# A change to a kernel

A Trainium2 kernel in Tile. Each change is traced through the code before it is run; then its result is given, and at the end why.

## The inputs

From the reference program:

~~~python
D_MODEL = 1024
BATCH = 1
SEQ = 256
DEPTH = 2
GRID_W = 64
CTX_LEN = 256
D_MIX = D_MODEL
N_MIXERS = 4
D_GROUP = D_MIX // N_MIXERS
D_FF = 2816
N_MOD = 9
EPS = 1e-6
POOL_WINDOWS = (2, 4, 8, 16)
POOL_CH = D_GROUP // len(POOL_WINDOWS)
HY_ORDER = 2
HY_SHORT = 3
HY_BANDS = 16
HY_EMB = 1 + 2 * HY_BANDS
HY_FFN = 64
HY_FILTER_CH = HY_ORDER * 2 * D_GROUP
HY_DECAY_MIN = -math.log(1e-2) / 1.5
HY_DECAY_MAX = -math.log(1e-2) / 0.3
GLA_HEADS = 4
GLA_DK = D_GROUP // 2 // GLA_HEADS
GLA_DV = D_GROUP // GLA_HEADS
GLA_QK = GLA_HEADS * GLA_DK
GLA_LOWRANK = 16
GLA_TAU = 16.0
GLA_CHUNK = 64
CONV_WIDTH = 31
COL_K = 0
COL_V = COL_K + GLA_QK
COL_GF = COL_V + D_GROUP
COL_GB = COL_GF + GLA_LOWRANK
COL_Q = COL_GB + GLA_LOWRANK
COL_R = COL_Q + GLA_QK
COL_POOL = COL_R + D_GROUP
COL_HY = COL_POOL + D_GROUP
COL_CONV = COL_HY + 3 * D_GROUP
P_IN = COL_CONV + 2 * D_GROUP
kernel_name = 'hybrid_prefix_diffusion_block'
~~~

The reference program's inputs, by name, type and shape:

~~~text
x: float32 [1, 256, 1024]
c: float32 [1, 1024]
ctx: float32 [1, 256, 1024]
c_ctx: float32 [1024]
ada_w: float32 [2, 1024, 9216]
ada_b: float32 [2, 9216]
ffn1_norm: float32 [2, 1024]
ffn1_wi: float32 [2, 1024, 5632]
ffn1_wo: float32 [2, 2816, 1024]
mix_norm: float32 [2, 1024]
w_in: float32 [2, 1024, 2336]
w_out: float32 [2, 1024, 1024]
pool_w: float32 [2, 4, 64, 64]
pool_scale: float32 [2, 256]
hy_short_w: float32 [2, 3, 768]
hy_short_b: float32 [2, 768]
hy_w1: float32 [2, 33, 64]
hy_b1: float32 [2, 64]
hy_w2: float32 [2, 64, 64]
hy_b2: float32 [2, 64]
hy_w3: float32 [2, 64, 1024]
hy_deltas: float32 [2, 1024]
hy_bias: float32 [2, 2, 256]
gla_gw_f: float32 [2, 16, 128]
gla_gb_f: float32 [2, 128]
gla_gw_b: float32 [2, 16, 128]
gla_gb_b: float32 [2, 128]
gla_norm: float32 [2, 64]
conv_dw_w: float32 [2, 31, 256]
conv_dw_b: float32 [2, 256]
conv_ln_g: float32 [2, 256]
conv_ln_b: float32 [2, 256]
ffn2_norm: float32 [2, 1024]
ffn2_wi: float32 [2, 1024, 5632]
ffn2_wo: float32 [2, 2816, 1024]
final_norm: float32 [1024]
~~~

## The kernel

This version passes the check below. Parts that the changes do not touch are left out, as marked.

~~~python
import math
from contextlib import ExitStack, contextmanager
import numpy as np
import concourse.bass as bass
import concourse.tile as tile
from concourse import mybir
F32 = mybir.dt.float32
F32R = mybir.dt.float32r
I32 = mybir.dt.int32
U8 = mybir.dt.uint8
AF = mybir.ActivationFunctionType
ALU = mybir.AluOpType
AX = mybir.AxisListType
P = 128
D = 1024
KT = D // P
S = 256
FF = 2816
FT = FF // P
EPS = 1e-6
NMOD = 9
P_IN = 2336
C_K, C_V, C_G, C_Q, C_R, C_POOL, C_HY, C_CONV = 0, 128, 384, 416, 544, 800, 1056, 1824
ORDER, NF, DG = 2, 256, 256
CW = 31
TAU = 16.0
QSCALE = 32.0 ** -0.5
MAGIC = 12582912.0
PRE, LATE = 400, 200
TWO_PI_HI = 6.28125
TWO_PI_LO = 2.0 * math.pi - 6.28125
VECS = [("ada_b", 72), ("ffn1_norm", 8), ("mix_norm", 8), ("ffn2_norm", 8), ("final_norm", 8), ("hy_short_w", 18),
        ("hy_short_b", 6), ("pool_scale", 2), ("conv_ln_g", 2), ("conv_ln_b", 2), ("conv_dw_b", 2), ("conv_dw_w", 62),
        ("gla_gb_f", 1), ("gla_gb_b", 1), ("gla_norm", 1)]
GROUPS = [(C_K, 128), (C_G, 160), (C_V, 256), (C_HY, 256), (C_HY + 256, 256), (C_HY + 512, 256),
          (C_CONV + 256, 256), (C_CONV, 256), (C_R, 256), (C_POOL, 256)]
class Builder:
    def __init__(self, ctx, tc, t, out):
        self.tc, self.nc, self.t, self.out = tc, tc.nc, t, out
        self.uid = 0
        pool = lambda name, bufs, **kw: ctx.enter_context(tc.tile_pool(name=name, bufs=bufs, **kw))
# ... lines 42 to 46 left out
        self.tp = pool("tmp", 6)
        self.rawp = pool("raw", 4)
        self.hip = pool("whi", 2)
        self.lop = pool("wlo", 2)
        self.bigp = pool("big", 2)
        self.accp = pool("acc", 2)
        self.psm = pool("psm", 4, space=bass.MemoryType.PSUM)
        self.psa = pool("psa", 4, space=bass.MemoryType.PSUM)
        self.drp = pool("dram", 1, space=bass.MemoryType.DRAM)
        self.consts()
    def nm(self, s):
        self.uid += 1
        return f"{s}_{self.uid}"
    def const(self, shape, dt=F32, name="c"):
        n = self.nm(name)
        return self.cp.tile(shape, dt, tag=n, name=n)
    def small(self, w, dt=F32, tag="sm16"):
        return self.sm.tile([P, w], dt, tag=tag, name=self.nm(tag))
    def h(self, shape=(P, 512), dt=F32, name="h"):
        return self.hp.tile(list(shape), dt, tag="h", name=self.nm(name))
    def tmp(self, shape=(P, 512), dt=F32, name="tmp"):
        return self.tp.tile(list(shape), dt, tag="tmp", name=self.nm(name))
    def big(self, shape, dt=F32, name="big"):
        return self.bigp.tile(list(shape), dt, tag="big", name=self.nm(name))
    def ps(self, shape=(P, 512)):
        return self.psm.tile(list(shape), F32, tag="psm", name=self.nm("psm"))
    def pa(self, shape=(P, 512)):
        return self.psa.tile(list(shape), F32, tag="psa", name=self.nm("psa"))
    @contextmanager
    def prio(self, delta):
        tc = self.tc
        base = tc.cur_priority
        tc.cur_priority = max(0, base + delta)
        start = tc.cur_priority
        yield
        tc.cur_priority = base + tc.cur_priority - start
    def consts(self):
        nc, t = self.nc, self.t
        self.ident = self.const([P, P], name="ident")
        nc.sync.dma_start(out=self.ident, in_=t["k_ident"])
        self.ones = self.const([P, P], name="ones")
        nc.gpsimd.memset(self.ones, 1.0)
        self.blk2 = self.const([P, 2], name="blk2")
        self.maskf = self.const([P, P], U8, name="maskf")
        self.maskb = self.const([P, P], U8, name="maskb")
        self.tneg = self.const([P, 2], name="tneg")
        self.cvec = self.const([P, KT, 2], name="cvec")
    def late_consts(self):
        nc, t = self.nc, self.t
        nc.gpsimd.dma_start(out=self.blk2, in_=t["k_blk2"])
        nc.gpsimd.dma_start(out=self.tneg, in_=t["k_tneg"])
        for src, dst in (("k_maskf", self.maskf), ("k_maskb", self.maskb)):
            m = self.tmp((P, P))
            nc.gpsimd.dma_start(out=m, in_=t[src])
            nc.vector.tensor_copy(dst, m)
    def split(self, hi, lo, src):
        self.nc.scalar.copy(hi, src)
        self.nc.vector.tensor_tensor(lo, src, hi.bitcast(F32), op=ALU.subtract)
    def mm3(self, ps, ah, al, bh, bl, first, last):
        mm = self.nc.tensor.matmul
        mm(ps, lhsT=ah, rhs=bh, start=first, stop=False)
        mm(ps, lhsT=ah, rhs=bl, start=False, stop=False)
        mm(ps, lhsT=al, rhs=bh, start=False, stop=last)
    def rsqrt(self, src, n, scale):
        nc = self.nc
        v = self.small(n)
        nc.vector.tensor_scalar(v, src, scale, EPS, op0=ALU.mult, op1=ALU.add)
        i1 = self.small(n, I32)
        nc.vector.tensor_single_scalar(i1, v.bitcast(I32), 1, op=ALU.logical_shift_right)
        i2 = self.small(n, I32)
        nc.vector.tensor_scalar(i2, i1, -1.0, float(0x5F3759DF), op0=ALU.mult, op1=ALU.add)
        y = i2.bitcast(F32)
        for _ in range(3):
            a = self.small(n)
            nc.vector.scalar_tensor_tensor(a, y, -0.5, y, op0=ALU.mult, op1=ALU.mult)
            b = self.small(n)
            nc.vector.tensor_tensor(b, a, v, op=ALU.mult)
            y2 = self.small(n)
            nc.vector.scalar_tensor_tensor(y2, b, 1.5, y, op0=ALU.add, op1=ALU.mult)
            y = y2
        return y
    def bcast(self, r, ntile):
        nc = self.nc
        ps = self.pa((P, ntile * P))
        dg = self.tmp((P, ntile, P), name="diag")
        for j in range(ntile):
            nc.vector.tensor_scalar(dg[:, j, :], self.ident, r[:, j:j + 1], None, op0=ALU.mult)
        for j in range(ntile):
            nc.tensor.matmul(ps[:, j * P:(j + 1) * P], lhsT=self.ones, rhs=dg[:, j, :], start=True, stop=True)
        return ps
    def vectors(self):
        nc = self.nc
        n = sum(c for _, c in VECS)
        vt = self.const([P, 2, n], name="vec")
        nc.sync.dma_start(out=vt, in_=self.t["vecs"].rearrange("l p n -> p l n"))
        self.vec = []
        for l in range(2):
            v, at = {}, 0
            for name, c in VECS:
                v[name] = vt[:, l, at:at + c]
                at += c
            self.vec.append(v)
    def ada_init(self):
        nc, t = self.nc, self.t
        craw = self.const([P, KT, 2], name="craw")
        nc.sync.dma_start(out=craw, in_=t["cvec"])
        nc.scalar.activation(self.cvec, craw, AF.Silu)
        self.c4 = self.const([P, KT, 4], F32R, name="c4")
        for v in range(2):
            self.split(self.c4[:, :, 2 * v], self.c4[:, :, 2 * v + 1], self.cvec[:, :, v])
        self.sum4 = self.const([4, 2], name="sum4")
        nc.gpsimd.dma_start(out=self.sum4, in_=t["k_sum4"])
        self.mods = [self.const([P, 2, 72], name="mods") for _ in range(2)]
        self.gs = {}
        self.gate = {}
    def ada_load(self, l, slab, half, pool, eng):
        w = pool.tile([P, 4, 512], F32, tag=pool is self.rawp and "raw" or "big", name=self.nm("adaw"))
        eng.dma_start(out=w, in_=self.t["ada_w"][l, slab][:, half * 4:half * 4 + 4])
        return w
    def ada_pe(self, l, slab, pool):
        nc = self.nc
        ps = self.pa((4, 512))
        for half in range(2):
            w = self.ada_load(l, slab, half, pool, nc.sync)
            wh, wl = self.whl((P, 4, 512))
            self.split(wh, wl, w)
            for k in range(4):
                c4 = self.c4[:, half * 4 + k, :]
                nc.tensor.matmul(ps, lhsT=c4, rhs=wh[:, k, :], start=half == 0 and k == 0, stop=False)
                nc.tensor.matmul(ps, lhsT=c4, rhs=wl[:, k, :], start=False, stop=half == 1 and k == 3)
        row = self.tmp((4, 512), name="row")
        nc.scalar.copy(row, ps)
        pt = self.pa((P, 4, 2))
        for j in range(4):
            nc.tensor.matmul(pt[:, j, :], lhsT=row[:, j * P:(j + 1) * P], rhs=self.sum4, start=True, stop=True)
        for v in range(2):
            nc.vector.tensor_tensor(self.mods[l][:, v, slab * 4:slab * 4 + 4], pt[:, :, v],
                                    self.vec[l]["ada_b"][:, slab * 4:slab * 4 + 4], op=ALU.add)
    def ada_group(self, l, chunks, vecs):
        nc = self.nc
        nv, nsl = len(vecs), 2 * len(chunks)
        red = self.redp(nv, nsl * 16)
        for i in range(nsl):
            slab = chunks[0] * 2 + i
            ws = []
            for half in range(2):
                ws.append(self.ada_load(l, slab, half, self.bigp, nc.sync))
            accs = [self.accp.tile([P, 512], F32, tag="acc", name=self.nm("acc")) for _ in vecs]
            for half in range(2):
                for vi, v in enumerate(vecs):
                    acc = accs[vi]
                    for k in range(4):
                        kk = half * 4 + k
                        sc = self.cvec[:, kk, v:v + 1]
                        if kk == 0:
                            nc.vector.tensor_scalar(acc, ws[half][:, k, :], sc, None, op0=ALU.mult)
                        else:
                            nc.vector.scalar_tensor_tensor(acc, ws[half][:, k, :], sc, acc, op0=ALU.mult, op1=ALU.add)
                    if half == 1:
                        tr = self.tmp(name="acct")
                        nc.vector.transpose(tr, acc)
                        nc.vector.tensor_reduce(red[:, vi, i * 16:i * 16 + 16], tr.rearrange("p (c q) -> p c q", q=32),
                                                axis=AX.X, op=ALU.add)
                    yield
        nt = nsl * 4
        ps = self.pa((P, nv, nt))
        sel = self.tmp((P, 4, P), name="sel")
        nc.gpsimd.dma_start(out=sel, in_=self.t["k_sel"].rearrange("p (q m) -> p q m", q=4))
        rv = red.rearrange("p v (n q) -> p q v n", q=4)
        for q in range(4):
            nc.tensor.matmul(ps, lhsT=sel[:, q, :], rhs=rv[:, q], start=q == 0, stop=q == 3)
        c0 = chunks[0] * 8
        for vi, v in enumerate(vecs):
            nc.vector.tensor_tensor(self.mods[l][:, v, c0:c0 + nt], ps[:, vi, :], self.vec[l]["ada_b"][:, c0:c0 + nt], op=ALU.add)
        self.derive(l, chunks, vecs)
        yield
    def redp(self, nv, n):
        nm = self.nm("red")
        return self.sm.tile([P, nv, n], F32, tag="red", name=nm, bufs=2)
    def derive(self, l, chunks, vecs):
        nc = self.nc
        names = {1: "ffn1", 4: "mix", 7: "ffn2"}
        for c in chunks:
            for v in vecs:
                m = self.mods[l][:, v, c * 8:c * 8 + 8]
                if c in names:
                    g = self.const([P, 8], name="gs")
                    nc.vector.scalar_tensor_tensor(g, m, 1.0, self.vec[l][names[c] + "_norm"], op0=ALU.add, op1=ALU.mult)
                    self.gs[l, names[c], v] = g
                elif c in (2, 8):
                    g = self.const([P, 8], name="gt")
                    nc.vector.tensor_scalar(g, m, 0.5, None, op0=ALU.mult)
                    self.gate[l, "ffn1" if c == 2 else "ffn2", v] = g
                elif c == 5:
                    self.gate[l, "mix", v] = m
    def shift(self, l, name, v):
        c = {"ffn1": 0, "mix": 3, "ffn2": 6}[name]
        return self.mods[l][:, v, c * 8:c * 8 + 8]
    def load_x(self):
        self.x = [self.xp.tile([P, 512], F32, tag="x", name=self.nm("x")) for _ in range(KT)]
        for m in range(KT):
            self.nc.sync.dma_start(out=self.x[m], in_=self.t["xt"][m])
            self.sumsq(m, 0, 512)
    def sumsq(self, m, lo, n):
        nc = self.nc
        sq = self.tmp((P, n), name="sq")
        nc.scalar.activation(sq, self.x[m][:, lo:lo + n], AF.Square)
        if m == 0:
            self.ss = [sq]
        elif m < KT - 1:
            nc.vector.tensor_tensor(self.ss[0], self.ss[0], sq, op=ALU.add)
        else:
            self.ss.append((lo, n, sq))
    def rstd(self, lo, n):
        nc = self.nc
        ps = self.pa((P, n // P))
        last, off = next((q, lo - a) for a, c, q in self.ss[1:] if a <= lo and lo + n <= a + c)
        for j in range(n // P):
            a = lo + j * P
            nc.tensor.matmul(ps[:, j:j + 1], lhsT=self.ss[0][:, a:a + P], rhs=self.ones[:, 0:1], start=True, stop=False)
            nc.tensor.matmul(ps[:, j:j + 1], lhsT=last[:, off + j * P:off + j * P + P], rhs=self.ones[:, 0:1], start=False, stop=True)
        return self.rsqrt(ps, n // P, 1.0 / D)
    def norm(self, l, name, T):
        nc = self.nc
        yh = [self.yp.tile([P, T], F32R, tag="y", name=self.nm("yh")) for _ in range(KT)]
        yl = [self.yp.tile([P, T], F32R, tag="y", name=self.nm("yl")) for _ in range(KT)]
        for v in range(T // S):
            rb = self.bcast(self.rstd(v * S, S), S // P)
            s = slice(v * S, v * S + S)
            for k in range(KT):
# ... lines 277 to 279 left out
                sh = self.shift(l, name, v)[:, k:k + 1]
                nc.scalar.activation(yh[k][:, s], a, AF.Identity, bias=sh)
                nc.vector.scalar_tensor_tensor(yl[k][:, s], a, sh, yh[k][:, s].bitcast(F32), op0=ALU.add, op1=ALU.subtract)
        return yh, yl
    def load(self, src):
        raw = self.rawp.tile(list(src.shape), F32, tag="raw", name=self.nm("raw"))
        self.nc.sync.dma_start(out=raw, in_=src)
        return raw
    def whl(self, shape):
        return (self.hip.tile(list(shape), F32R, tag="whi", name=self.nm("whi")),
                self.lop.tile(list(shape), F32R, tag="wlo", name=self.nm("wlo")))
    def project(self, m, wh, wl, act, gate, T, last):
        nc = self.nc
        n = len(act)
        parts = [(v * S, S) for v in range(T // S)] if last and m == KT - 1 else [(0, T)]
        for lo, w in parts:
            ps = self.ps((P, w))
            for i, (k, hi, lw) in enumerate(act):
                self.mm3(ps, wh[:, k], wl[:, k], hi[:, lo:lo + w], lw[:, lo:lo + w], i == 0, i == n - 1)
            for v in range(lo // S, (lo + w) // S):
                s = slice(v * S, v * S + S)
                nc.vector.scalar_tensor_tensor(self.x[m][:, s], ps[:, v * S - lo:v * S - lo + S], gate[v][:, m:m + 1],
                                               self.x[m][:, s], op0=ALU.mult, op1=ALU.add)
            if last:
                self.sumsq(m, lo, w)
    def ffn(self, l, name, T, fill):
        nc = self.nc
        wi, wo = self.t[name + "_wi"][l], self.t[name + "_wo"][l]
        yh, yl = self.norm(l, name, T)
        for half, (f0, f1) in enumerate(((0, 12), (12, 22))):
            hs = []
            for f in range(f0, f1):
                wh, wl = self.whl((P, 2 * KT, P))
                self.split(wh, wl, self.load(wi[f]))
                hh, hl = self.h((P, T), F32R, "hh"), self.h((P, T), F32R, "hl")
                for s in [slice(v * S, v * S + S) for v in range(T // S)] if f == 0 else [slice(0, T)]:
                    n = s.stop - s.start
                    pg, pv = self.ps((P, n)), self.ps((P, n))
                    for k in range(KT):
                        self.mm3(pg, wh[:, k, :], wl[:, k, :], yh[k][:, s], yl[k][:, s], k == 0, k == KT - 1)
                    for k in range(KT):
                        self.mm3(pv, wh[:, KT + k, :], wl[:, KT + k, :], yh[k][:, s], yl[k][:, s], k == 0, k == KT - 1)
                    sg = self.tmp((P, n), name="sg")
                    nc.scalar.activation(sg, pg, AF.Silu)
                    nc.vector.tensor_tensor(sg, pv, sg, op=ALU.mult)
                    self.split(hh[:, s], hl[:, s], sg)
                hs.append((f - f0, hh, hl))
                fill()
            n = f1 - f0
            gate = [self.gate[l, name, v] for v in range(T // S)]
            for m in range(KT):
                wh, wl = self.whl((P, n, P))
                self.split(wh, wl, self.load(wo[m][:, f0:f1]))
                self.project(m, wh, wl, hs, gate, T, half == 1)
                if half == 0 or m < KT - 2:
                    fill()
    def spectra(self, l):
        nc, t = self.nc, self.t
        z = self.tmp((33, NF), name="z")
        nc.gpsimd.dma_start(out=z, in_=t["k_z"])
        wt = self.tmp((64, 130), name="hw")
        nc.gpsimd.dma_start(out=wt, in_=t["hy_mlp"][l])
        cur, k = z, 33
        for j in range(2):
            ps = self.pa((64, NF))
            nc.tensor.matmul(ps, lhsT=wt[:k, 64 * j:64 * j + 64], rhs=cur[:k, :], start=True, stop=True)
            a = self.tmp((64, NF), name="arg")
            nc.vector.tensor_scalar(a, ps, wt[:, 128 + j:129 + j], None, op0=ALU.add)
            q = self.tmp((64, NF), name="quo")
            nc.vector.tensor_scalar(q, a, 1.0 / (2.0 * math.pi), MAGIC, op0=ALU.mult, op1=ALU.add)
            nc.vector.tensor_scalar(q, q, MAGIC, None, op0=ALU.subtract)
            nc.vector.scalar_tensor_tensor(a, q, -TWO_PI_HI, a, op0=ALU.mult, op1=ALU.add)
            nc.vector.scalar_tensor_tensor(a, q, -TWO_PI_LO, a, op0=ALU.mult, op1=ALU.add)
            nc.vector.tensor_scalar(a, a, -math.pi, math.pi, op0=ALU.max, op1=ALU.min)
            nxt = self.tmp((64, NF), name="sin")
            nc.scalar.activation(nxt, a, AF.Sin)
            cur, k = nxt, 64
        ht = []
        w3 = [self.h((64, 512), name="w3") for _ in range(2)]
        dl = [self.h((P, 512), name="dl") for _ in range(2)]
        for o in range(2):
            nc.gpsimd.dma_start(out=w3[o], in_=t["hy_w3"][l][:, o * 512:o * 512 + 512])
            nc.gpsimd.dma_start(out=dl[o], in_=t["hy_deltas"][l:l + 1, o * 512:o * 512 + 512].broadcast_to([P, 512]))
            nc.scalar.activation(dl[o], dl[o], AF.Abs)
        for tt in range(2):
            row = []
            for o in range(2):
                ps = self.pa()
                nc.tensor.matmul(ps, lhsT=cur[:, tt * P:(tt + 1) * P], rhs=w3[o], start=True, stop=True)
                dec = self.tmp(name="dec")
                nc.scalar.activation(dec, dl[o], AF.Exp, scale=self.tneg[:, tt:tt + 1])
                hh = self.h(name="filt")
                nc.vector.tensor_tensor(hh, ps, dec, op=ALU.mult)
                row.append(hh)
            ht.append(row)
        nps = self.pa((P, 2, 256))
        for o in range(2):
            i = 0
            for tt in range(2):
                ab = self.tmp(name="abs")
                nc.scalar.activation(ab, ht[tt][o], AF.Abs)
                for dr in range(2):
                    nc.tensor.matmul(nps[:, o, :], lhsT=self.ones, rhs=ab[:, dr * 256:dr * 256 + 256], start=i == 0, stop=i == 3)
                    i += 1
        rinv = self.tmp((P, 2, 256), name="rinv")
        nc.vector.tensor_scalar(rinv, nps, EPS, None, op0=ALU.add)
        nc.vector.reciprocal(rinv, rinv)
        bias = self.h((P, 512), name="hyb")
        nc.gpsimd.dma_start(out=bias, in_=t["hy_bias"][l].rearrange("a b -> (a b)").unsqueeze(0).broadcast_to([P, 512]))
        eo = [[self.h((P, 2, 256), name="eo") for _ in range(2)] for _ in range(2)]
        for tt in range(2):
            for o in range(2):
                f, b = ht[tt][o][:, 0:256], ht[tt][o][:, 256:512]
                if tt == 0:
                    nc.vector.memset(ht[tt][o][0:1, 256:512], 0.0)
                nc.vector.tensor_tensor(eo[0][tt][:, o, :], f, b, op=ALU.add)
                nc.vector.tensor_tensor(eo[1][tt][:, o, :], f, b, op=ALU.subtract)
        for i, name in enumerate(("k_cos", "k_sin")):
            m = self.h((P, 2, NF), name="dft")
            nc.gpsimd.dma_start(out=m, in_=t[name].rearrange("(a p) f -> p a f", p=P))
            for ft in range(2):
                ps = self.pa((P, 2, 256))
                for tt in range(2):
                    nc.tensor.matmul(ps, lhsT=m[:, tt, ft * P:(ft + 1) * P], rhs=eo[i][tt], start=tt == 0, stop=tt == 1)
                sp = self.tmp((P, 2, 256), name="sp")
                nc.vector.tensor_tensor(sp, ps, rinv, op=ALU.mult)
                if i == 0:
                    nc.vector.tensor_tensor(sp, sp, bias.rearrange("p (o c) -> p o c", o=2), op=ALU.add)
                nc.gpsimd.dma_start(out=self.spec[l][i, ft], in_=sp)
    def mix(self, l, last):
        nc, t = self.nc, self.t
        T = S if last else 2 * S
        nq = T // S
        w = t["w_in"][l]
        vec = self.vec[l]
        yh, yl = self.norm(l, "mix", 2 * S)
        self.mh, self.ml = {}, {}
        def fm(wg, c, n, TT, lo=0):
            wh, wl = wg
            ps = self.ps((P, TT - lo))
            for k in range(KT):
                self.mm3(ps[:n], wh[:, k, c:c + n], wl[:, k, c:c + n], yh[k][:, lo:TT], yl[k][:, lo:TT], k == 0, k == KT - 1)
            return ps
        def group(c0, n):
            at = KT * sum(c for _, c in GROUPS[:GROUPS.index((c0, n))])
            with self.prio(-PRE):
                wh, wl = self.whl((P, KT, n))
                self.split(wh, wl, self.load(w[:, at:at + KT * n].rearrange("p (k n) -> p k n", k=KT)))
            return wh, wl
        def tm(wg, tt):
            ps = self.ps((P, 256))
            s = slice(tt * P, tt * P + P)
            for k in range(KT):
                self.mm3(ps, yh[k][:, s], yl[k][:, s], wg[0][:, k, :], wg[1][:, k, :], k == 0, k == KT - 1)
            return ps
        wk, wgq = group(C_K, P), group(C_G, 32 + P)
        kk, gg, qq = self.h(name="k"), self.h((32, 512), name="g"), self.h((P, T), name="q")
        for v in range(2):
            s = slice(v * S, v * S + S)
            nc.scalar.copy(kk[:, s], fm(wk, 0, P, s.stop, s.start))
            nc.scalar.copy(gg[:, s], fm(wgq, 0, 32, s.stop, s.start)[:32])
        nc.scalar.copy(qq, fm(wgq, 32, P, T))
        wg = group(C_V, 256)
        vv = []
        for tt in range(4):
            if tt % 2 == 0:
                v2 = self.h((P, 2, 256), name="v")
            nc.scalar.copy(v2[:, tt % 2, :], tm(wg, tt))
            vv.append(v2[:, tt % 2, :])
        self.gla(l, kk, gg, qq, vv, nq)
        uc = []
        for g in range(3):
            wg = group(C_HY + g * 256, 256)
            for i in range(2):
# ... lines 454 to 457 left out
                sw = vec["hy_short_w"]
                with self.prio(-PRE):
                    nc.scalar.activation(u, pv, AF.Identity, scale=sw[:, 6 + ch:7 + ch], bias=vec["hy_short_b"][:, ch:ch + 1])
                    nc.vector.scalar_tensor_tensor(u[:, :, 1:S], pv[:, :, 0:S - 1], sw[:, ch:ch + 1], u[:, :, 1:S],
                                                   op0=ALU.mult, op1=ALU.add)
                    nc.vector.scalar_tensor_tensor(u[:, :, 0:S - 1], pv[:, :, 1:S], sw[:, 12 + ch:13 + ch], u[:, :, 0:S - 1],
                                                   op0=ALU.mult, op1=ALU.add)
                uc.append(u.rearrange("p s n -> p (s n)"))
        self.hyena(l, uc, nq)
        wg = group(C_CONV + 256, 256)
        wa = group(C_CONV, 256)
        glu = self.big((P, 2, 2, 288), name="glu")
        nc.gpsimd.memset(glu, 0.0)
        for i in range(2):
            pg = fm(wg, i * P, P, T)
            pv = fm(wa, i * P, P, T)
            th = self.tmp((P, T), name="th")
            with self.prio(-PRE):
                nc.scalar.activation(th, pg, AF.Tanh, scale=0.5)
                nc.vector.scalar_tensor_tensor(glu[:, i, :nq, 15:271], th.rearrange("p (s n) -> p s n", n=S), 1.0,
                                               pv.rearrange("p (s n) -> p s n", n=S), op0=ALU.add, op1=ALU.mult)
        wg = group(C_R, 256)
        for i in range(2):
            r = self.h((P, T), name="r")
            with self.prio(-PRE):
                nc.scalar.activation(r, fm(wg, i * P, P, T), AF.Silu)
            self.rr.append(r)
        self.gla_gate(l, nq)
        wg = group(C_POOL, 256)
        up = []
        for tt in range(T // P):
            ps = tm(wg, tt)
            u = self.h((P, 2, 2, P), name="up")
            with self.prio(-PRE):
                nc.gpsimd.memset(u, 0.0)
                pv = ps.rearrange("p (a b c) -> p a b c", a=2, b=2)
                for b in range(2):
                    nc.scalar.copy(u[:, :, b, 64 * b:64 * b + 64], pv[:, :, b, :])
            up.append(u)
        self.pool(l, up, nq)
        cacc = []
# ... lines 499 to 520 left out
    def mixed(self, k, src):
        T = src.shape[1]
        self.mh[k] = self.yp.tile([P, T], F32R, tag="y", name=self.nm("mh"))
        self.ml[k] = self.yp.tile([P, T], F32R, tag="y", name=self.nm("ml"))
        self.split(self.mh[k], self.ml[k], src)
    def conv_norm(self, l, cacc, nq):
        nc = self.nc
        T = nq * S
# ... lines 529 to 539 left out
        ps = self.pa((P, n))
# ... lines 541 to 548 left out
    def hyena(self, l, uc, nq):
        nc, t = self.nc, self.t
        T = nq * S
        def dftm(name):
            m = self.h((P, 2, NF), name="dft")
            nc.sync.dma_start(out=m, in_=t[name].rearrange("(a p) f -> p a f", p=P))
            return m
        fwd = [dftm("k_cos"), dftm("k_sin")]
        inv = [dftm("k_icos"), dftm("k_isin")]
        sp = [[None] * 2 for _ in range(2)]
# ... lines 559 to 562 left out
        def tok(pair):
            res = []
            for tt in range(2):
                ps = self.pa((P, nq, 2, P))
                for s in range(nq):
                    for c in range(2):
                        nc.tensor.transpose(ps[:, s, c, :], pair[c][:, s * S + tt * P:s * S + tt * P + P], self.ident)
                o = self.h((P, nq, 256), name="tok")
                nc.scalar.copy(o, ps.rearrange("p s c n -> p s (c n)"))
                res.append(o)
            return res
# ... lines 574 to 621 left out
    def pool(self, l, up, nq):
        nc, t = self.nc, self.t
        T = nq * S
# ... lines 625 to 643 left out
    def gla(self, l, kk, gg, qq, vv, nq):
        nc, t = self.nc, self.t
        vec = self.vec[l]
        NC = 8
# ... lines 648 to 699 left out
        before = [dict(), dict()]
        fin = [None, None]
        for seq in (1, 0):
            for d in range(2):
                s = fin[d]
                chunks = range(4) if d == 0 else range(3, -1, -1)
                for ci, c in enumerate(chunks):
                    gc = seq * 4 + c
                    before[d][gc] = s
                    if seq == 0 and ci == 3:
                        break
                    tt, off = gc // 2, 64 * (gc % 2)
                    up = self.pa((P, 256))
                    nc.tensor.matmul(up, lhsT=kdt[d][off:off + 64, tt * P:(tt + 1) * P], rhs=vv[tt][off:off + 64, :],
                                     start=True, stop=True)
                    ns = self.stp(name="st")
                    if s is None:
                        nc.vector.tensor_copy(ns, up)
                    else:
                        nc.vector.scalar_tensor_tensor(ns, s, dec[d][:, gc:gc + 1], up, op0=ALU.mult, op1=ALU.add)
                    s = ns
                fin[d] = s
            if seq == 1 and nq == 1:
                continue
            self.gla_read(seq, ke, qbd, vv, before)
        self.rr = []
    def gla_gate(self, l, nq):
# ... lines 727 to 729 left out
        T = nq * S
        n = T // P
        ss = self.pa((P, 2, n, 2))
        for pair in range(2):
            sq = self.tmp((P, T), name="osq")
            nc.scalar.activation(sq, self.ot[pair][:, :T], AF.Square)
            for j in range(n):
                nc.tensor.matmul(ss[:, pair, j, :], lhsT=sq[:, j * P:(j + 1) * P], rhs=self.blk2, start=True, stop=True)
        r = self.rsqrt(ss.rearrange("p a j h -> p (a j h)"), 4 * n, 1.0 / 64.0)
        for pair in range(2):
            rx = self.tmp((P, 2 * n, 64), name="rx")
            nc.vector.tensor_copy(rx, r[:, pair * 2 * n:(pair + 1) * 2 * n].unsqueeze(2).broadcast_to([P, 2 * n, 64]))
            rxf = rx.rearrange("p a b -> p (a b)")
            rb = self.pa((P, T))
            for j in range(n):
                nc.tensor.matmul(rb[:, j * P:(j + 1) * P], lhsT=rxf[:, j * P:(j + 1) * P], rhs=self.ident, start=True, stop=True)
            o = self.ot[pair][:, :T]
            nc.vector.scalar_tensor_tensor(o, o, vec["gla_norm"], rb, op0=ALU.mult, op1=ALU.mult)
            nc.vector.tensor_tensor(o, o, rr[pair], op=ALU.mult)
            self.mixed(4 + pair, o)
    def stp(self, name):
        return self.sm.tile([P, 256], F32, tag="st", name=self.nm(name), bufs=8)
    def gla_read(self, seq, ke, qbd, vv, before):
        nc = self.nc
        if seq == self.nq - 1:
            self.ot = [self.h((P, self.nq * S), name="ot") for _ in range(2)]
        po = [self.pa((P, 2, S)) for _ in range(2)]
        for cp in range(2):
            tt = seq * 2 + cp
            tok = slice(tt * P, tt * P + P)
            am = []
            for d in range(2):
                pm = self.pa((P, 4, P))
                nc.tensor.matmul(pm, lhsT=ke[d][:, tok], rhs=qbd[d][:, :, tok], start=True, stop=True)
                am.append(self.tmp((P, 4, P), name="am"))
                nc.gpsimd.memset(am[d], 0.0)
                nc.vector.copy_predicated(am[d], (self.maskf, self.maskb)[d].unsqueeze(1).broadcast_to([P, 4, P]), pm)
            a = am[0]
            nc.vector.tensor_tensor(a, am[0], am[1], op=ALU.add)
            for pair in range(2):
                hs = slice(2 * pair, 2 * pair + 2)
                hc = slice(pair * P, pair * P + P)
                terms = [(po[pair][:, :, cp * P:cp * P + P], vv[tt][:, hc], a[:, hs, :])]
                for c in (2 * cp, 2 * cp + 1):
                    gc = seq * 4 + c
                    for d in range(2):
                        if before[d][gc] is not None:
                            terms.append((po[pair][:, :, c * 64:c * 64 + 64], before[d][gc][:, hc],
                                          qbd[d][:, hs, gc * 64:gc * 64 + 64]))
                for i, (dst, lh, rh) in enumerate(terms):
                    nc.tensor.matmul(dst, lhsT=lh, rhs=rh, start=i == 0, stop=i == len(terms) - 1)
        for pair in range(2):
            for h2 in range(2):
                nc.scalar.copy(self.ot[pair][64 * h2:64 * h2 + 64, seq * S:(seq + 1) * S], po[pair][64 * h2:64 * h2 + 64, h2, :])
    def finish(self):
        nc = self.nc
        rb = self.bcast(self.rstd(0, S), 2)
        for k in range(KT):
            o = self.h((P, S), name="fin")
            nc.vector.scalar_tensor_tensor(o, self.x[k][:, :S], self.vec[1]["final_norm"][:, k:k + 1], rb, op0=ALU.mult, op1=ALU.mult)
            nc.sync.dma_start(out=self.out[k], in_=o)
    def run(self):
        self.spec = [self.drp.tile([2, 2, P, 512], F32, tag=f"spec{l}", name=f"spec{l}") for l in range(2)]
        self.vectors()
        self.ada_init()
        self.load_x()
        for slab, pool in ((0, self.rawp), (2, self.rawp), (1, self.bigp), (3, self.rawp)):
            self.ada_pe(0, slab, pool)
        self.derive(0, [0, 1], [0, 1])
        self.late_consts()
        with self.prio(LATE):
            self.spectra(0)
        def filler(per, *groups):
            def units():
                for g in groups:
                    yield from self.ada_group(*g)
            g = units()
            acc = [0.0]
            def fill(n=None):
                acc[0] += per if n is None else n
                while acc[0] >= 1.0:
                    acc[0] -= 1.0
                    with self.prio(LATE):
                        if next(g, "end") == "end":
                            acc[0] = -1e9
            return fill
        two = [0, 1]
        fill = filler(1.2, (0, [2], two), (0, [3, 4, 5], two))
        self.ffn(0, "ffn1", 512, fill)
        fill(1e6)
        self.mix(0, False)
        for slab in range(12, 18):
            self.ada_pe(0, slab, self.rawp)
        self.derive(0, [6, 7, 8], two)
        self.spectra(1)
        fill = filler(1.4, (1, [0, 1, 2], two), (1, [3, 4], two))
        self.ffn(0, "ffn2", 512, fill)
        fill(1e6)
        fill = filler(0.6, (1, [5, 6, 7, 8], [0]))
        self.ffn(1, "ffn1", 512, fill)
        fill(1e6)
        self.mix(1, True)
        self.ffn(1, "ffn2", S, lambda: None)
        self.finish()
def _constants():
    f = np.float32
    k = {}
    k["k_ident"] = np.eye(P, dtype=f)
    sel = np.zeros((P, 4, P), f)
    for q in range(4):
        for pb in range(4):
            for c in range(32):
                sel[pb * 32 + c, q, q * 32 + c] = 1
    k["k_sel"] = sel.reshape(P, 4 * P)
    k["k_sum4"] = np.array([[1, 0], [1, 0], [0, 1], [0, 1]], f)
    blk = np.zeros((P, 2), f)
    blk[:64, 0] = 1
    blk[64:, 1] = 1
    k["k_blk2"] = blk
    j, c = np.arange(P)[:, None], np.arange(P)[None, :]
    same = j // 64 == c // 64
    k["k_maskf"] = ((j <= c) & same).astype(f)
    k["k_maskb"] = ((j >= c) & same).astype(f)
    n = S
    tl = np.linspace(0.0, 1.0, n, dtype=f)
    k["k_tneg"] = np.ascontiguousarray((-tl).reshape(2, P).T)
    wpos = (f(2.0 * math.pi / n) * np.arange(n, dtype=f)).astype(f)
    bands = np.linspace(1e-4, 15, 16, dtype=f)
    ang = (bands[None, :] * wpos[:, None]).astype(f).astype(np.float64)
    k["k_z"] = np.ascontiguousarray(np.concatenate([tl[:, None], np.cos(ang).astype(f), (-np.sin(ang)).astype(f)], 1).T)
    th = 2.0 * math.pi * np.outer(np.arange(n), np.arange(NF) + 0.5) / 512.0
    k["k_cos"] = np.cos(th).astype(f)
    k["k_sin"] = np.sin(th).astype(f)
    k["k_icos"] = np.ascontiguousarray((np.cos(th) / 256.0).astype(f).T)
    k["k_isin"] = np.ascontiguousarray((np.sin(th) / 256.0).astype(f).T)
    def box(m, w):
        pos = np.arange(m)
        lo, hi = np.clip(pos - w // 2, 0, m), np.clip(pos - w // 2 + w, 0, m)
        b = np.zeros((m, m))
        for i in range(m):
            b[i, lo[i]:hi[i]] = 1.0 / (hi[i] - lo[i])
        return b
    pm = np.zeros((2, 4, n, n))
    for i, w in enumerate((2, 4, 8, 16)):
        pm[0, i] = (np.kron(box(4, w), box(64, w)) - np.eye(n)).T
        pm[1, i] = (box(n, w) - np.eye(n)).T
    k["k_pool"] = pm.astype(f)
    return k
def _layout(x, c, ctx, c_ctx, **w):
    con = np.ascontiguousarray
    L = 2
# ... lines 881 to 883 left out
    a["ada_w"] = con(w["ada_w"].reshape(L, KT, P, 18, 512).transpose(0, 3, 2, 1, 4))
    for f in ("ffn1", "ffn2"):
        a[f + "_wi"] = con(w[f + "_wi"].reshape(L, KT, P, 2, FT, P)[:, :, :, ::-1].transpose(0, 4, 2, 3, 1, 5)
                           .reshape(L, FT, P, 2 * KT, P))
# ... lines 888 to 892 left out
    for name, n in VECS:
# ... lines 894 to 896 left out
        elif name == "gla_norm":
            v = np.concatenate([v, v], -1)
        cols.append(v.reshape(L, n, P).transpose(0, 2, 1))
    a["vecs"] = con(np.concatenate(cols, -1))
    mlp = np.zeros((L, 64, 130), np.float32)
# ... lines 902 to 904 left out
    mlp[:, :, 129] = w["hy_b2"]
    a["hy_mlp"] = mlp
    for name in ("hy_w3", "hy_deltas", "hy_bias"):
        a[name] = con(w[name])
    pw = np.zeros((L, 2, P, P), np.float32)
# ... lines 910 to 915 left out
    a["pool_w"], a["gla_gw"] = pw, gw
    return a
def build(tc, t, out):
    with ExitStack() as ctx:
        Builder(ctx, tc, t, out).run()
def kernel(**inputs):
    import concourse.bacc as bacc
    from concourse.bass_utils import run_bass_kernel_spmd
    nc = bacc.Bacc("TRN2", target_bir_lowering=False, num_devices=1)
# ... lines 925 to 927 left out
    for name, a in host.items():
        arrays[f"in_{name}_dram"] = a
        t[name] = nc.dram_tensor(f"in_{name}_dram", a.shape, mybir.dt.from_np(a.dtype), kind="ExternalInput").ap()
    out = nc.dram_tensor("out_0_dram", (KT, P, S), F32, kind="ExternalOutput").ap()
# ... lines 932 to 936 left out
~~~

## The check

Each version is built for the chip and then run in the instruction-level simulator with its race detector on. The run must end, and the outputs must be finite and agree with the reference within bounds. A version can fail by a data race, a semaphore race, a deadlock, NaN or inf, wrong values, a read of memory that it has not written, or a refusal by the build. The simulator fills memory that was never written with NaN and refuses most reads of bytes that still belong to an earlier tile. Tile gives a tile its slot at its first write; tiles of one tag take their slots in the order in which the code first writes them, while other ready work may be reordered; a deadlock over slots is found when the kernel is built. The race detector takes semaphore waits and drains, with what follows from them, as order. Queue order serves between TensorE's matmuls and transposes, except in the row-tile case below; on another engine it does not order a compute instruction's write after an earlier compute instruction's read, whatever the distance. It also counts as data races, when nothing orders them, two engines on one PSUM bank and 32-partition quadrant, reads included; two matmuls from different row tiles of one tiling mode into one bank and quadrant; and two Pool instructions in which different Q7 cores both read or both write the same 16 partitions, the cores being counted from each operand's start partition. A wait on an engine's compute instruction covers its earlier compute instructions. Most reads of SBUF or PSUM bytes last written under another tensor's name are refused, padding included.

## Change 1, to the kernel above

~~~diff
--- before.py
+++ after.py
@@ -80,6 +80,20 @@
         start = tc.cur_priority
         yield
         tc.cur_priority = base + tc.cur_priority - start
+    def mark(self):
+        found = {}
+        for i in reversed(self.nc.cur_bb.bb.instructions):
+            if i.engine in (mybir.EngineType.DVE, mybir.EngineType.SP) and i.engine not in found:
+                found[i.engine] = i
+                if len(found) == 2:
+                    break
+        return found
+    @contextmanager
+    def after(self, mark):
+        with ExitStack() as es:
+            for i in mark.values():
+                es.enter_context(self.tc.issue_after(i))
+            yield
     def consts(self):
         nc, t = self.nc, self.t
         self.ident = self.const([P, P], name="ident")
@@ -94,7 +108,6 @@
     def late_consts(self):
         nc, t = self.nc, self.t
         nc.gpsimd.dma_start(out=self.blk2, in_=t["k_blk2"])
-        nc.gpsimd.dma_start(out=self.tneg, in_=t["k_tneg"])
         for src, dst in (("k_maskf", self.maskf), ("k_maskb", self.maskb)):
             m = self.tmp((P, P))
             nc.gpsimd.dma_start(out=m, in_=t[src])
@@ -324,21 +337,30 @@
                     nc.vector.tensor_tensor(sg, pv, sg, op=ALU.mult)
                     self.split(hh[:, s], hl[:, s], sg)
                 hs.append((f - f0, hh, hl))
-                fill()
+                fill(1.0)
             n = f1 - f0
             gate = [self.gate[l, name, v] for v in range(T // S)]
             for m in range(KT):
                 wh, wl = self.whl((P, n, P))
                 self.split(wh, wl, self.load(wo[m][:, f0:f1]))
                 self.project(m, wh, wl, hs, gate, T, half == 1)
-                if half == 0 or m < KT - 2:
-                    fill()
+                if half == 0 or m < KT - 3:
+                    fill(0.5)
     def spectra(self, l):
         nc, t = self.nc, self.t
-        z = self.tmp((33, NF), name="z")
-        nc.gpsimd.dma_start(out=z, in_=t["k_z"])
-        wt = self.tmp((64, 130), name="hw")
-        nc.gpsimd.dma_start(out=wt, in_=t["hy_mlp"][l])
+        z, wt = self.h((33, NF), name="z"), self.h((64, 130), name="hw")
+        bias = self.h((1, 512), name="hyb")
+        row = [self.h((1, 512), name="dl") for _ in range(2)]
+        w3 = [self.h((64, 512), name="w3") for _ in range(2)]
+        nc.sync.dma_start(out=z, in_=t["k_z"])
+        nc.sync.dma_start(out=wt, in_=t["hy_mlp"][l])
+        for o in range(2):
+            nc.sync.dma_start(out=row[o], in_=t["hy_deltas"][l:l + 1, o * 512:o * 512 + 512])
+            nc.sync.dma_start(out=w3[o], in_=t["hy_w3"][l][:, o * 512:o * 512 + 512])
+        nc.sync.dma_start(out=bias, in_=t["hy_bias"][l:l + 1].rearrange("l a b -> l (a b)"))
+        dft = [self.h((P, 2, NF), name="dft") for _ in range(2)]
+        for i, name in enumerate(("k_cos", "k_sin")):
+            nc.sync.dma_start(out=dft[i], in_=t[name].rearrange("(a p) f -> p a f", p=P))
         cur, k = z, 33
         for j in range(2):
             ps = self.pa((64, NF))
@@ -355,14 +377,12 @@
             nc.scalar.activation(nxt, a, AF.Sin)
             cur, k = nxt, 64
         ht = []
-        w3 = [self.h((64, 512), name="w3") for _ in range(2)]
-        dl = [self.h((P, 512), name="dl") for _ in range(2)]
+        dl = [self.pa() for _ in range(2)]
         for o in range(2):
-            nc.gpsimd.dma_start(out=w3[o], in_=t["hy_w3"][l][:, o * 512:o * 512 + 512])
-            nc.gpsimd.dma_start(out=dl[o], in_=t["hy_deltas"][l:l + 1, o * 512:o * 512 + 512].broadcast_to([P, 512]))
-            nc.scalar.activation(dl[o], dl[o], AF.Abs)
+            nc.scalar.activation(row[o], row[o], AF.Abs)
+            nc.tensor.matmul(dl[o], lhsT=self.ones[0:1, :], rhs=row[o], start=True, stop=True)
         for tt in range(2):
-            row = []
+            hrow = []
             for o in range(2):
                 ps = self.pa()
                 nc.tensor.matmul(ps, lhsT=cur[:, tt * P:(tt + 1) * P], rhs=w3[o], start=True, stop=True)
@@ -370,8 +390,8 @@
                 nc.scalar.activation(dec, dl[o], AF.Exp, scale=self.tneg[:, tt:tt + 1])
                 hh = self.h(name="filt")
                 nc.vector.tensor_tensor(hh, ps, dec, op=ALU.mult)
-                row.append(hh)
-            ht.append(row)
+                hrow.append(hh)
+            ht.append(hrow)
         nps = self.pa((P, 2, 256))
         for o in range(2):
             i = 0
@@ -381,30 +401,26 @@
                 for dr in range(2):
                     nc.tensor.matmul(nps[:, o, :], lhsT=self.ones, rhs=ab[:, dr * 256:dr * 256 + 256], start=i == 0, stop=i == 3)
                     i += 1
-        rinv = self.tmp((P, 2, 256), name="rinv")
+        rinv = self.h((P, 2, 256), name="rinv")
         nc.vector.tensor_scalar(rinv, nps, EPS, None, op0=ALU.add)
         nc.vector.reciprocal(rinv, rinv)
-        bias = self.h((P, 512), name="hyb")
-        nc.gpsimd.dma_start(out=bias, in_=t["hy_bias"][l].rearrange("a b -> (a b)").unsqueeze(0).broadcast_to([P, 512]))
         eo = [[self.h((P, 2, 256), name="eo") for _ in range(2)] for _ in range(2)]
         for tt in range(2):
             for o in range(2):
-                f, b = ht[tt][o][:, 0:256], ht[tt][o][:, 256:512]
+                hv = ht[tt][o].rearrange("p (d n) -> p d n", d=2)
+                nc.vector.tensor_tensor(hv, hv, rinv[:, o:o + 1, :].broadcast_to([P, 2, 256]), op=ALU.mult)
                 if tt == 0:
-                    nc.vector.memset(ht[tt][o][0:1, 256:512], 0.0)
-                nc.vector.tensor_tensor(eo[0][tt][:, o, :], f, b, op=ALU.add)
-                nc.vector.tensor_tensor(eo[1][tt][:, o, :], f, b, op=ALU.subtract)
-        for i, name in enumerate(("k_cos", "k_sin")):
-            m = self.h((P, 2, NF), name="dft")
-            nc.gpsimd.dma_start(out=m, in_=t[name].rearrange("(a p) f -> p a f", p=P))
+                    nc.vector.memset(hv[0:1, 1, :], 0.0)
+                nc.vector.tensor_tensor(eo[0][tt][:, o, :], hv[:, 0, :], hv[:, 1, :], op=ALU.add)
+                nc.vector.tensor_tensor(eo[1][tt][:, o, :], hv[:, 0, :], hv[:, 1, :], op=ALU.subtract)
+        nc.vector.tensor_tensor(eo[0][0][0:1], eo[0][0][0:1], bias.rearrange("p (o n) -> p o n", o=2), op=ALU.add)
+        for i, m in enumerate(dft):
             for ft in range(2):
                 ps = self.pa((P, 2, 256))
                 for tt in range(2):
                     nc.tensor.matmul(ps, lhsT=m[:, tt, ft * P:(ft + 1) * P], rhs=eo[i][tt], start=tt == 0, stop=tt == 1)
                 sp = self.tmp((P, 2, 256), name="sp")
-                nc.vector.tensor_tensor(sp, ps, rinv, op=ALU.mult)
-                if i == 0:
-                    nc.vector.tensor_tensor(sp, sp, bias.rearrange("p (o c) -> p o c", o=2), op=ALU.add)
+                nc.scalar.copy(sp, ps)
                 nc.gpsimd.dma_start(out=self.spec[l][i, ft], in_=sp)
     def mix(self, l, last):
         nc, t = self.nc, self.t
@@ -793,43 +809,42 @@
         self.vectors()
         self.ada_init()
         self.load_x()
+        nc = self.nc
+        nc.sync.dma_start(out=self.tneg, in_=self.t["k_tneg"])
+        self.spectra(0)
         for slab, pool in ((0, self.rawp), (2, self.rawp), (1, self.bigp), (3, self.rawp)):
             self.ada_pe(0, slab, pool)
         self.derive(0, [0, 1], [0, 1])
-        self.late_consts()
-        with self.prio(LATE):
-            self.spectra(0)
         def filler(per, *groups):
             def units():
                 for g in groups:
                     yield from self.ada_group(*g)
             g = units()
             acc = [0.0]
-            def fill(n=None):
-                acc[0] += per if n is None else n
+            def fill(w):
+                acc[0] += per * w
+                m = self.mark()
                 while acc[0] >= 1.0:
                     acc[0] -= 1.0
-                    with self.prio(LATE):
+                    with self.after(m):
                         if next(g, "end") == "end":
                             acc[0] = -1e9
             return fill
         two = [0, 1]
-        fill = filler(1.2, (0, [2], two), (0, [3, 4, 5], two))
+        fill = filler(1.0, (0, [2], two), (0, [3, 4, 5], two), (0, [6, 7], two))
         self.ffn(0, "ffn1", 512, fill)
         fill(1e6)
+        self.late_consts()
         self.mix(0, False)
-        for slab in range(12, 18):
-            self.ada_pe(0, slab, self.rawp)
-        self.derive(0, [6, 7, 8], two)
         self.spectra(1)
-        fill = filler(1.4, (1, [0, 1, 2], two), (1, [3, 4], two))
+        fill = filler(1.0, (0, [8], two), (1, [0, 1, 2], two), (1, [3, 4], two))
         self.ffn(0, "ffn2", 512, fill)
         fill(1e6)
-        fill = filler(0.6, (1, [5, 6, 7, 8], [0]))
+        fill = filler(0.5, (1, [5, 6, 7, 8], [0]))
         self.ffn(1, "ffn1", 512, fill)
         fill(1e6)
         self.mix(1, True)
-        self.ffn(1, "ffn2", S, lambda: None)
+        self.ffn(1, "ffn2", S, lambda w: None)
         self.finish()
 def _constants():
     f = np.float32
~~~

### Trace

1. The hunks, in order.
   - `mark` and `after` are added. They look up the last DVE and SP instructions traced and wrap later ones in `issue_after`. No buffer is touched.
   - `late_consts` loses the `tneg` load.
   - The fills in `ffn` become weighted, `fill(1.0)` and `fill(0.5)`, and the second stops at `m < KT - 3`.
   - `spectra`: `z`, `wt`, `bias`, `row`, `w3` and `dft` become tag "h" tiles loaded on SP. `dl` becomes two "psa" tiles filled by K=1 matmuls. `rinv` moves from "tmp" to "h", normalisation moves to the time domain, the bias goes to row t=0, and `sp` becomes a ScalarE copy.
   - `run`: `tneg` is loaded on SP, `spectra(0)` comes before `ada_pe`, `late_consts` comes before `mix(0)`, and slabs 12 to 17 move from `ada_pe` to fillers.

2. Does any trace-time lookup miss its key? `ada_group` has its `yield` inside the `vi` loop. With two vecs that is 2 halves x 2 = 4 units per slab, plus one final unit.
   - Group `(0, [8], two)` has nsl = 2, so 8 + 1 = 9 units, and `derive` runs in the ninth.
   - `ffn(0, "ffn2")` reads `self.gate[l, name, v]` after the first f loop, which calls `fill(1.0)` 12 times at per = 1.0. That is 12 units: the ninth has run and `gate[0,"ffn2",0..1]` exists.
   - `(0, [2], two)` in ffn1 is likewise 9 of 12.
   - `norm(0,"ffn2")` needs chunks 6 and 7, which come from the ffn1 filler. That filler totals 9 + 25 + 17 = 51 units and is flushed by `fill(1e6)`.
   - Layer 1 chunks 0, 1, 2, 3, 4 are flushed before `ffn(1,"ffn1")`, and 5 to 8 for v=0 before `mix(1, True)`.

   Every name is set in time.

3. Does `fill` terminate? `acc` rises by `per * w`, and the loop draws units until "end" sets it to -1e9. A flush after the end gives about -1e9 + 1e6, which is below 1. It stops.

4. Can `issue_after` close a cycle? `m = self.mark()` is taken before the units are traced, so edges run from filler instructions to earlier ones on the same engine. In the f loop the DVE mark is the subtract of `split(hh..)`, and the SP mark the newest load. Neither depends on later instructions unless a slot forces it. Slots of one tag go in code order, so an earlier tile never waits on a later one's slot. The edges are NoSync and only add order. Whether `cur_bb.bb.instructions` holds the traced list is not printed; a missing engine would merely leave its edge out.

5. Does "tmp" (6 slots) run out? `self.ss` holds tiles from `load_x` until `rstd`: `ss[0]` and the m=7 square, so 2 slots, leaving 4.
   - In `spectra(0)`, j=0 uses `a`, `q`, `nxt`. At j=1, `cur`, `a`, `q` are live, and the new `nxt` can take the slot of `q` after its last read.
   - Later come `cur` and `dec`, then `ab`, then `sp`, each short-lived.
   - Before `spectra(1)` the last projection, if split in two as `project` does, holds 3 tiles, leaving 3. `cur`, `a`, `q` fill them; `q` is freed by the second `scalar_tensor_tensor` before Sin writes `nxt`.
   - In the fillers `acct` and `sel` are used within one unit, against 3 held.

   No wait depends on a later instruction.

6. Does "h" run out? Its size is left out, but in `ffn` half 0 needs 12 x 2 = 24 live tiles, so at least 24 must exist. `spectra` uses 2 + 1 + 2 + 2 + 2 = 9 inputs, 4 `filt`, 1 `rinv` and 4 `eo`: 18 even if none were freed. At `spectra(0)` nothing else printed holds the tag. At `spectra(1)` the remaining tiles of mix have no reader traced later in the printed code.

7. Does "psa" (4 slots) run out with `dl` held? The order is ps(j0), ps(j1), dl0, dl1, four filter `ps`, `nps`. During the tt loop dl0 and dl1 take two slots and successive `ps` rotate through the other two, each freed by `nc.vector.tensor_tensor(hh, ps, dec...)`. `dec` needs only `dl` and `tneg`. `nps` finds a slot. The following `ada_pe` needs two at most.

8. Is the K=1 matmul legal and ordered? `lhsT=self.ones[0:1, :]` is [1,128], `row[o]` is [1,512], the output [128,512] fp32, exactly one 2 KiB bank. Both operands start at partition 0, and other spectra matmuls also start at 0, so no different row tile of the same mode meets it in a bank. `row[o]` is filled by DMA, then Abs in place on the same single partition. The result is |delta| on every partition, as the former broadcast gave. ScalarE may read PSUM, so Exp with `scale=self.tneg[:, tt:tt+1]` is legal. The PSUM accesses are through one tile, so Tile orders engines on that bank.

9. Who writes each operand first? `tneg` is loaded in `run` before `spectra(0)`. `z` has all 33 rows written, `wt` all 64 x 130, `bias` and `row` one full row. `bias` is read only at partition 0. `maskf`, `maskb` and `blk2` are needed by the gla functions in `mix`, after the moved `late_consts`. `self.spec` is set on the first line of `run`.

10. Is the arithmetic the same? `hv` splits 512 into d=2, n=256, matching the former `f` and `b`. `rinv[:, o:o+1, :]` broadcasts over d, per channel and order. The ones matmul makes it equal on all partitions, so scaling before a time-axis DFT equals scaling after. `ab` reads the filters before the in-place multiply, and Tile tracks that WAR. The zeroed row `hv[0:1, 1, :]` comes after the multiply and before the sums.
    The bias formerly went to every cosine frequency. Now it is added to `eo[0][0][0:1]`, t=0, where `k_cos[0,:] = cos(0) = 1`, so each frequency receives it once. `eo[1]` gets none, as before. The (a b) flattening matches (o n).

11. Engine rules on the new instructions: the DVE multiply has two SBUF inputs both starting at partition 0, as does the bias add, so the quadrant warning does not apply. `nc.scalar.copy(sp, ps)` reads PSUM and writes SBUF, and the GpSimd DMA reads SBUF only. SP loads have equal dtypes, so HWDGE needs no cast. No allocation grows beyond existing tag maxima; `red` still peaks at 2 x 96.

12. Chunks 6 to 8 now use the fp32 DVE path plus `sel`, already used for 2 to 5, so values stay within rounding. Parts of mix and hyena are unseen, but the diff does not alter them.

13. Weighing up: no fault was found. The riskiest new access is the two `dl` banks held across the filter loop. It is closed by the four-slot count and by the multiply freeing each `ps`. Next is the late gate of chunk 8, closed by 9 units against 12 fills. The residual risk is the builder's treatment of `mark` and `issue_after`. The forecast is a pass.

Verdict before the run: it passes the check (chance of passing: 83 in 100).

### Result

The version passed the check.

## Why change 1 passed

A near version deadlocked:

~~~text
DeadlockException: Deadlock detected!
Tile adaw_1041_5665 (needed by I-5666, InstDMACopy from kernel.py::177) is waiting for a slot of tag 'big' of pool 'big' (bufs=2); all of that tag's slots are held by adaw_1003_5385, adaw_1004_5387.
Tile whi_1015_5462 (needed by I-5466, InstTensorCopy from kernel.py::116) is waiting for a slot of tag 'whi' of pool 'whi' (bufs=2); all of that tag's slots are held by whi_1007_5395, whi_991_5266.
Tile quo_891_5003 (needed by I-5004, InstTensorScalarPtr from kernel.py::371) is waiting for a slot of tag 'tmp' of pool 'tmp' (bufs=6); all of that tag's slots are held by arg_890_5001, hw_881_4982, hyb_882_4983, sq_854_4725, sq_877_4951, sq_879_4979.
[cut]
~~~

From that version to this one:

~~~diff
--- before.py
+++ after.py
@@ -349,6 +349,6 @@
     def spectra(self, l):
         nc, t = self.nc, self.t
-        z, wt = self.tmp((33, NF), name="z"), self.tmp((64, 130), name="hw")
-        bias = self.tmp((1, 512), name="hyb")
+        z, wt = self.h((33, NF), name="z"), self.h((64, 130), name="hw")
+        bias = self.h((1, 512), name="hyb")
         row = [self.h((1, 512), name="dl") for _ in range(2)]
         w3 = [self.h((64, 512), name="w3") for _ in range(2)]
@@ -402,5 +402,5 @@
                     nc.tensor.matmul(nps[:, o, :], lhsT=self.ones, rhs=ab[:, dr * 256:dr * 256 + 256], start=i == 0, stop=i == 3)
                     i += 1
-        rinv = self.tmp((P, 2, 256), name="rinv")
+        rinv = self.h((P, 2, 256), name="rinv")
         nc.vector.tensor_scalar(rinv, nps, EPS, None, op0=ALU.add)
         nc.vector.reciprocal(rinv, rinv)
~~~

The tightest place is tag "tmp" (6 slots) in `spectra(1)`. The tail of `mix(0)` leaves three `sq` tiles, freed only by `rstd` in the next `norm`, traced after `spectra(1)` and drawing its PSUM tile from "psa" behind the spectra's own. So three slots remain. With `z`, `wt` and `bias` in `self.h`, iteration j=0 needs `a`, `q`, `nxt`: at most three. At j=1 `cur` is last read by the matmul that comes before `a` is written, so `a`, `q`, `nxt` again need at most three.

The near version took `z`, `wt`, `bias` from `self.tmp`. Its message lists `sq_854`, `sq_877`, `sq_879`, `hw_881`, `hyb_882`, `arg_890`: six. `arg_890` most likely took `z`'s slot after the first matmul. `quo_891` then has none: `arg_890` is finished only through `quo`, `hw_881` is read again at j=1, `hyb_882` only at the end, and the `sq` tiles wait for `rstd`. The "whi" and "big" waits are likely consequences.

In the kernel before the change, `z` and `wt` were in "tmp" but `bias` was in `h`, allocated late, so `quo` could follow `z`. The rule, slots given at first write in code order, comes from the check's statement of Tile; the message shows the full tag.

On a chip. No chip run of this version is shown, and a pass in the simulator leaves that open.

The trace in hindsight. The forecast was right. Step 5 decided it: it counted three held squares after a split last projection, leaving three, and fitted `cur`, `a`, `q` with `q` freed before Sin. The near version's list confirms the three squares. One detail of step 5 is false, on the safe side: at j=1 `cur` is last read by the matmul whose result `a` is computed from, so `cur`, `a`, `q` are not live together. Step 13 ranked the two `dl` banks as the riskiest access; the near run shows the "tmp" count was the tighter place. Step 6 leans on the unprinted "h" pool size, bounded below by 12 x 2 = 24 tiles against 2 + 1 + 2 + 2 + 2 + 4 + 1 + 4 = 18, and on unprinted mix lines. The pass shows that `mark` and `issue_after` do not break the build; whether `mark` found both engines, the doubt of step 4, is not shown.

To carry over. When loads are hoisted to the head of a routine, count the slots of their tag at each later first write, including tiles an earlier phase keeps until a reader traced after the routine.
